# A change to a kernel

A Trainium2 kernel in raw Bass. Each change is traced through the code before it is run; then its result is given, and at the end why.

## The inputs

From the reference program:

~~~python
D_MODEL = 1024
BATCH = 1
SEQ = 256
DEPTH = 2
N_A_LAYERS = DEPTH // 2
N_B_LAYERS = DEPTH - N_A_LAYERS
A_HEADS = 4
A_QK_DIM = D_MODEL // 2 // A_HEADS
A_V_DIM = D_MODEL // A_HEADS
A_CHUNK = 64
GATE_SOFTCAP = 15.0
A_IN_DIM = 2 * A_HEADS * A_QK_DIM + 2 * A_HEADS * A_V_DIM + 2 * A_HEADS
B_GROUPS = ((128, 1), (512, 4), (2048, 16))
N_GROUPS = len(B_GROUPS)
B_HEAD_DIM = 64
B_HEADS = D_MODEL // B_HEAD_DIM
B_BLOCK = 128
REL_BUCKETS = 32
REL_MAX_DIST = 2048
D_FF = 2816
CONV_WIDTH = 3
EPS = 1e-6
kernel_name = "yoco_mlstm_dilated_attn_convffn"
_drawn_inputs = setup_inputs
def setup_inputs(seed: int = 0) -> dict:
    key = jax.random.key(seed)
    ks = jax.random.split(key, 20)
    f32 = jnp.float32
    nrm = lambda k, s, sc: jax.random.normal(k, s, f32) * sc
    att_w = N_GROUPS * B_HEADS * B_HEAD_DIM
    return {
        "x": nrm(ks[0], (BATCH, SEQ, D_MODEL), 1.0),
        "a_norm_g": 1.0 + nrm(ks[1], (N_A_LAYERS, D_MODEL), 0.02),
        "a_w_in": nrm(ks[2], (N_A_LAYERS, D_MODEL, A_IN_DIM), D_MODEL ** -0.5),
        "a_b_if": jnp.concatenate([nrm(ks[3], (N_A_LAYERS, A_HEADS), 0.1),
                                   3.0 + 3.0 * jax.random.uniform(ks[4], (N_A_LAYERS, A_HEADS), f32)], axis=-1),
        "a_hnorm_g": 1.0 + nrm(ks[5], (N_A_LAYERS, A_HEADS, A_V_DIM), 0.02),
        "a_w_out": nrm(ks[6], (N_A_LAYERS, A_HEADS * A_V_DIM, D_MODEL), (A_HEADS * A_V_DIM) ** -0.5),
        "kv_norm_g": 1.0 + nrm(ks[7], (D_MODEL,), 0.02),
        "w_kv": nrm(ks[8], (D_MODEL, 2 * att_w), D_MODEL ** -0.5),
        "b_norm_g": 1.0 + nrm(ks[9], (N_B_LAYERS, D_MODEL), 0.02),
        "b_w_q": nrm(ks[10], (N_B_LAYERS, D_MODEL, att_w), D_MODEL ** -0.5),
        "b_w_out": nrm(ks[11], (N_B_LAYERS, B_HEADS * B_HEAD_DIM, D_MODEL), (B_HEADS * B_HEAD_DIM) ** -0.5),
        "rel_bias": nrm(ks[12], (REL_BUCKETS, N_GROUPS * B_HEADS), 0.5),
        "f_norm_g": 1.0 + nrm(ks[13], (DEPTH, D_MODEL), 0.02),
        "f_w_up": nrm(ks[14], (DEPTH, D_MODEL, 2 * D_FF), D_MODEL ** -0.5),
        "f_conv_w": nrm(ks[15], (DEPTH, CONV_WIDTH, 2 * D_FF), CONV_WIDTH ** -0.5),
        "f_conv_b": nrm(ks[16], (DEPTH, 2 * D_FF), 0.01),
        "f_w_down": nrm(ks[17], (DEPTH, D_FF, D_MODEL), D_FF ** -0.5),
        "final_norm_g": 1.0 + nrm(ks[18], (D_MODEL,), 0.02),
    }
def setup_inputs(seed=0):
    import zlib
    import numpy as np
    out = dict(_drawn_inputs(seed))
    spreads = {}
    factors = {'a_hnorm_g': 4.619,
     'kv_norm_g': 8.0,
     'b_norm_g': 8.0,
     'f_norm_g': 2.861,
     'f_conv_b': 5.929,
     'final_norm_g': 2.901}
    for name, (base, spread) in spreads.items():
        noise = np.random.default_rng([zlib.crc32(name.encode()), seed]).standard_normal(out[name].shape)
        drawn = base * np.exp(spread * noise) if base else spread * noise
        out[name] = __import__('jax').numpy.asarray(drawn.astype(out[name].dtype))
    for name, factor in factors.items():
        out[name] = (out[name] * factor).astype(out[name].dtype)
    return out
~~~

## The kernel

This version passes the check below. Parts that the changes do not touch are left out, as marked.

~~~python
from contextlib import ExitStack
import concourse.bass as bass
import numpy as np
from concourse import mybir
P = 128
D = 1024
S = 256
KD = D // P
NT = S // P
CW = 256
SLOT = KD * CW
RING = 3
AH, DK, DV = 4, 128, 256
FF = 2816
KF = FF // P
PAIRS = FF // CW
NG, BH, DH = 3, 16, 64
HB = CW // DH
NHB = BH // HB
EPS = 1e-6
CAP = 15.0
BUCKETS, MAXD = 32, 2048
GROUPS = ((128, 1), (512, 4), (2048, 16))
DIST = 384
MASKED = -1e30
DOWN_K = ((0, 8), (8, 16), (16, 22))
U_IN, U_AOUT = 0, 12
U_UP0, U_DOWN0 = 16, 38
U_QKV, U_BOUT = 50, 86
U_UP1, U_DOWN1 = 90, 112
U_END = 124
T_IN, T_AOUT = U_IN, U_AOUT
T_UP0, T_DOWN0 = 16, 38
T_QKV, T_BOUT = 42, 78
T_UP1, T_DOWN1 = 82, 104
E_UP0, E_QKV, E_UP1, E_END = 24, 68, 140, 184
WARM = 18
PIECE = 2
SHARE = 7
OB0, OB1 = ((4, 5), (0, 1), (2, 3), (4, 5)), ((0, 1), (2, 3), (4, 5), (0, 1))
HEAD_K = 6
Y_POOL = 5
FB = (2, 3, 0, 1)
PV_BANK = (5, 4)
V_A, V_KV, V_B, V_F0, V_F1, V_FIN, V_HN = range(0, 56, 8)
V_CONV = 56
V_END = V_CONV + 2 * 4 * 2 * KF
BODY = (("q", 1), ("k", 1), ("q", 2), ("k", 2), ("v", 0), ("v", 1), ("v", 2), ("q", 0), ("k", 0))
U_BODY = 52
F32 = mybir.dt.float32
F32R = mybir.dt.float32r
ALU = mybir.AluOpType
ACT = mybir.ActivationFunctionType
def distance_tables():
    dist = 255 - np.arange(DIST)
    exact = BUCKETS // 2
    d = np.maximum(dist, 0)
    ratio = np.log(np.maximum(d, 1) / exact) / np.log(MAXD / exact)
    large = np.minimum(exact + (ratio * (BUCKETS - exact)).astype(np.int64), BUCKETS - 1)
    bucket = np.where(d < exact, d, large)
    onehot = (bucket[None, :] == np.arange(BUCKETS)[:, None]).astype(np.float32)
    mask = np.stack([np.where((dist >= 0) & (dist % dil == 0) & (dist <= win), 0.0, MASKED)
                     for win, dil in GROUPS]).astype(np.float32)
    group = np.repeat(np.eye(NG, dtype=np.float32), BH, axis=1)
    return onehot, mask, group
def build(nc, xT, vectors, b_if, a_w_in, a_w_out, w_kv, b_w_q, b_w_out, rel_bias, f_w_up,
          f_w_down, onehot, mask, group, out):
    ctx = ExitStack()
    with ctx:
        sems = {}
        def sem(name):
            sems[name] = ctx.enter_context(nc.semaphore(name))
            return sems[name]
        at = [(int(nc.sbuf_base) + 63) // 64 * 64]
        def place(name, shape, dt=F32, arena=None):
            cur = at if arena is None else arena
            n = 4
            for s in shape[1:]:
                n *= s
            t = nc.alloc_sbuf_tensor_at(name, shape, dt, offset=cur[0])
            cur[0] += (n + 63) // 64 * 64
            return t
        raw = [place(f"raw{s}", [P, SLOT]) for s in range(RING)]
        whi = [place(f"whi{s}", [P, KD, CW], F32R) for s in range(RING)]
        wlo = [place(f"wlo{s}", [P, KD, CW], F32R) for s in range(RING)]
        X = place("X", [P, KD, S])
        xsA = place("xsA", [P, KD, 2, S], F32R)
        xsB = place("xsB", [P, KD, 2, S], F32R)
        ident = place("ident", [P, P])
        ones = place("ones", [P, P])
        vcols = place("vcols", [P, V_END])
        acc = place("acc", [P, S])
        sqf = place("sqf", [P, S])
        rstd = place("rstd", [P, S + NT])
        bif = place("bif", [AH, 2])
        epsc = place("epsc", [P, 1])
        onec = place("onec", [P, 1])
        wroot = place("wroot", [P, 1])
        base = at[0]
        ar = [base]
        hm = place("hm", [P, AH, 2, S], F32, ar)
        hsq = place("hsq", [P, AH, 2, S], F32, ar)
        wg = place("wg", [P, KD, 2 * AH], F32, ar)
        wg4 = place("wg4", [P, KD, 4, 32], F32R, ar)
        gtmp = place("gtmp", [64, S], F32, ar)
        qk_at = ar[0]
        qT = place("qT", [P, AH, S], F32, ar)
        kT = place("kT", [P, AH, S], F32, ar)
        Vm = place("Vm", [P, NT, AH * DV], F32, ar)
        sig = place("sig", [P, KD, S], F32, ar)
        gz = place("gz", [AH, 2, S], F32, ar)
        gt = place("gt", [AH, 2, S], F32, ar)
        gp = place("gp", [AH, S], F32, ar)
        gl = place("gl", [AH, S], F32, ar)
        gn = place("gn", [AH, S], F32, ar)
        gc = place("gc", [AH, S], F32, ar)
        gm = place("gm", [AH, S], F32, ar)
        gd = place("gd", [AH, S], F32, ar)
        gx = place("gx", [AH, S], F32, ar)
        gones = place("gones", [AH, S], F32, ar)
        sel = place("sel", [64, AH, P], F32, ar)
        selr = place("selr", [64, AH, P], F32R, ar)
        gmx = place("gmx", [64, 2, S], F32R, ar)
        bv = place("bv", [NG * BH, DIST], F32, ar)
        oh = place("oh", [BUCKETS, DIST], F32, ar)
        mk = place("mk", [NG, DIST], F32, ar)
        gs = place("gs", [NG, NG * BH], F32, ar)
        rb = place("rb", [BUCKETS, NG * BH], F32, ar)
        cS = place("cS", [P, NT, AH], F32, ar)
        EE = place("EE", [P, AH, 384], F32, ar)
        SD = place("SD", [P, AH, 384], F32, ar)
        EB = place("EB", [P, AH, S], F32, ar)
# ... lines 133 to 140 left out
        QT = place("QT", [P, NG, 2, S], F32, ar)
        KT = place("KT", [P, NG, 2, S], F32, ar)
        Vh = place("Vh", [P, NT, NG, CW], F32R, ar)
        Vl = place("Vl", [P, NT, NG, CW], F32R, ar)
        PTh = place("PTh", [P, HB, NG, 3, P], F32R, ar)
        PTl = place("PTl", [P, HB, NG, 3, P], F32R, ar)
        Bi = place("Bi", [P, 2, NG, S], F32, ar)
        SB = place("SB", [P, 2, NG * S], F32, ar)
# ... lines 149 to 156 left out
        Y = place("Y", [P, KD, S], F32, ar)
        assert at[0] <= nc.sbuf_usable_end
        bank = [ctx.enter_context(nc.psum_tensor(f"bank{b}", [P, 512], F32)) for b in range(3)]
        s_ps = ctx.enter_context(nc.psum_tensor("banks345", [P, 1536], F32))
        t_ps = ctx.enter_context(nc.psum_tensor("banks67", [P, 1024], F32))
# ... lines 162 to 165 left out
        def sq(q):
            return sqf[:, :] if q == 8 * 5 - 1 else bank[6 + q % 2][:, 0:S]
        bvd = nc.dram_tensor("bias_by_distance", (NG * BH, DIST), F32, kind="Internal")
        raw_in = [sem(f"raw_in{s}") for s in range(RING)]
        hi_done = [sem(f"hi_done{s}") for s in range(RING)]
        lo_done = [sem(f"lo_done{s}") for s in range(RING)]
        w_used = [sem(f"w_used{s}") for s in range(RING)]
        x_in = [sem("x_in0"), sem("x_in1")]
        first_in, first_hi = [[sem(f"{n}{u}") for u in range(2)] for n in ("first_in", "first_hi")]
# ... lines 175 to 215 left out
        block = ctx.enter_context(nc.Block())
        def rnd(n, i=0, step=0):
            return n // RING + i * (step // RING) if step else n // RING
        def ge(eng, s, v):
            if not (isinstance(v, int) and v <= 0):
                eng.wait_ge(s, v)
        def col(c):
            return vcols[:, c:c + 1]
        def head_out(hb, h, part):
            rows = slice((h % 2) * DH, (h % 2 + 1) * DH)
            dst = aTs[rows, bass.ds(hb * 2 + h // 2, 1), part, :]\
                .rearrange("p a (b t) -> p (a b) t", b=NT)
            src = bank[PV_BANK[h // 2]][rows, (h % 2) * S:(h % 2 + 1) * S]\
                .rearrange("p (b t) -> p b t", b=NT)[:, :, ::-1]
            return dst, src
        def n_v(n):
            last, j = divmod(n - U_BODY, 27)
            return last * 18 + 2 * (j - 4)
        def head_of(s):
            return 2 * (s // 4) + s % 2, s // 2 % 2
        def score_out(s):
            w = NG * P * (1 + s // 2 % 2)
            c = s % 2 * (768 if s // 2 % 2 else 512)
            return s_ps[:, c:c + w]
        def in_bank(t):
            return 5 if t == 3 else t % 3
        def qkv_bank(u, c, prologue):
            return 5 if prologue and 2 * u + c == 3 else (2 * u + c) % 3
        def conv_col(layer, tap, ch):
            return vcols[:, bass.ds(ch + (V_CONV + (4 * layer + tap) * 2 * KF), 1)]
        @block.sync
        def _(sp):
            def load(n, i, step, src, nk):
                s = n % RING
                if n >= RING:
                    sp.wait_ge(lo_done[s], rnd(n, i, step))
                sp.dma_start(raw[s][:, 0:nk * CW].rearrange("p (k c) -> p k c", c=CW),
                             src).then_inc(raw_in[s], 16)
            def cols(w, c):
                return w.rearrange("(k p) n -> p k n", p=P)[:, :, bass.ds(c, CW)]
# ... lines 256 to 262 left out
            for half in range(2):
                ks = slice(4 * half, 4 * half + 4)
                sp.dma_start(raw[1][:, half * SLOT // 2:(half + 1) * SLOT // 2]
                             .rearrange("p (k c) -> p k c", c=CW), cols(w_in, CW)[:, ks, :])\
                    .then_inc(raw_in[1] if half else first_in[1], 16)
            for u in range(2, 12):
                if u == 4:
                    sp.wait_ge(share_lo, 1)
                load(U_IN + u, 0, 0, cols(w_in, u * CW), KD)
            for u in range(4):
                load(U_AOUT + u, 0, 0, cols(a_w_out[0], u * CW), KD)
            def ffn(layer, u_up, u_down):
                w = f_w_up[layer]
                def pair(n, i, step, p):
                    load(n, i, step, cols(w, p * CW), KD)
                    load(n + 1, i, step, cols(w, p * CW + FF), KD)
# ... lines 279 to 284 left out
                with sp.Fori(0, 4) as i:
                    for j, (k0, k1) in enumerate(DOWN_K):
                        load(u_down + j, i, 3, wd[:, k0:k1, bass.ds(i * CW, CW)], k1 - k0)
            ffn(0, U_UP0, U_DOWN0)
            def block_unit(n, i, step, hb, kind, g):
                w = b_w_q[0] if kind == "q" else w_kv
                load(n, i, step, cols(w, hb * CW + (g + NG * (kind == "v")) * D), KD)
# ... lines 292 to 300 left out
            ffn(1, U_UP1, U_DOWN1)
            for done, n, k0, k1 in ((yn_done, 2, 0, 2), (yn_done, Y_POOL, 2, Y_POOL),
                                    (yp_done, 2, Y_POOL, Y_POOL + 2),
                                    (yp_done, KD - Y_POOL, Y_POOL + 2, KD)):
                sp.wait_ge(done, n)
                sp.dma_start(out[:, k0:k1, :], Y[:, k0:k1, :]).then_inc(y_out, 16)
            sp.wait_ge(y_out, 16 * 4)
            sp.wait_ge(bv_out, 16)
        @block.gpsimd
        def _(pool):
            g = nc.gpsimd
            g.memset(epsc[:], EPS).then_inc(consts, 1)
            g.memset(ones[:], 1.0).then_inc(consts, 1)
            g.memset(wg4[:, :, :, :].bitcast(F32), 0.0).then_inc(consts, 1)
            g.memset(ident[:], 0.0).then_inc(consts, 1)
            g.memset(gmx[:, :, :].bitcast(F32), 0.0).then_inc(consts, 1)
            g.memset(sel[:], 0.0).then_inc(consts, 1)
            g.memset(onec[:], 1.0).then_inc(consts, 1)
            g.memset(gones[:], 1.0).then_inc(consts, 1)
            pool.wait_ge(consts, 8)
            g.affine_select(out=ident[:], in_=ident[:], compare_op=ALU.not_equal, fill=1.0, base=0,
                            pattern=[[-1, P]], channel_multiplier=1).then_inc(consts, 1)
            for base_ in (0, -32):
                g.affine_select(out=sel[:], in_=sel[:], compare_op=ALU.not_equal, fill=1.0,
                                base=base_, pattern=[[-1, AH], [0, P]], channel_multiplier=1)\
                    .then_inc(consts, 1)
                pool.wait_ge(consts, 10 if base_ == 0 else 11)
            g.tensor_copy(selr[:, :, :], sel[:, :, :]).then_inc(consts, 1)
            def lo(n, i=0, step=0, k0=0):
                s = n % RING
                pool.wait_ge(hi_done[s], rnd(n, i, step) + 1)
                for ka in range(k0 - k0 % PIECE, KD, PIECE):
                    kb, ka = ka + PIECE, max(ka, k0)
                    o = g.tensor_tensor(wlo[s][:, ka:kb, :], raw[s][:, ka * CW:kb * CW]
                                        .rearrange("p (k c) -> p k c", c=CW),
                                        whi[s][:, ka:kb, :].bitcast(F32), ALU.subtract)
                o.then_inc(lo_done[s], 1)
            for n in range(U_IN, 6):
                if n % RING:
                    lo(n, k0=SHARE if n == 1 else 0)
            pool.wait_ge(dm_exp, 2 * AH)
            g.affine_select(out=EE[:, :, 0:S], in_=EE[:, :, 0:S], compare_op=ALU.is_ge, fill=0.0,
                            base=0, pattern=[[0, AH], [1, S]], channel_multiplier=-1)\
                .then_inc(dm_done, 1)
            g.affine_select(out=EE[:, :, S:384], in_=EE[:, :, S:384], compare_op=ALU.is_ge,
                            fill=0.0, base=0, pattern=[[0, AH], [1, P]], channel_multiplier=-1)\
                .then_inc(dm_done, 1)
            with pool.Fori(0, (U_END - 7) // RING) as i:
                for n in (7, 8):
                    lo(n, i, RING)
            pool.wait_ge(rstd_done, 5)
            for k in range(Y_POOL, KD):
                pool.wait_ge(yg_done, k - Y_POOL + 1)
                g.tensor_tensor(Y[:, k, :], Y[:, k, :], rstd[:, 0:S], ALU.mult)\
                    .then_inc(yp_done, 1)
        @block.scalar
        def _(act):
            a = nc.scalar
            def hi(n, i=0, step=0, k0=0, k1=KD):
                s = n % RING
                act.wait_ge(raw_in[s], (rnd(n, i, step) + 1) * 16)
                if n >= RING:
                    act.wait_ge(w_used[s], rnd(n, i, step))
                o = a.activation(whi[s][:, k0:k1, :], raw[s][:, k0 * CW:k1 * CW]
                                 .rearrange("p (k c) -> p k c", c=CW), ACT.Copy)
                if k1 == KD:
                    o.then_inc(hi_done[s], 1)
            def gained(k, sets):
                for dst, gain in sets:
                    a.activation(dst[:, bass.ds(k, 1), 0, :], X[:, bass.ds(k, 1), :], ACT.Copy,
                                 scale=vcols[:, bass.ds(k + gain, 1)]).then_inc(xhi_done, 1)
            def squared(k, q):
                a.activation(sq(q), X[:, bass.ds(k, 1), :].rearrange("p a t -> p (a t)"),
                             ACT.Square).then_inc(sq_done, 1)
            def post(k, q, sets, i=0, dq=0):
                act.wait_ge(x_new, q + i * dq + (1 - KD))
                act.wait_ge(acc_done, q + i * dq - 1)
                gained(k, sets)
                squared(k, q)
            def warm_root():
                a.activation(wroot[:, :], epsc[:, :], ACT.Sqrt).then_inc(warm, 1)
            def root_of(s, width, b):
                act.wait_ge(ss_done, s + 1)
                if s:
                    act.wait_ge(rstd_done, s)
                a.activation(rstd[:, 0:width], bank[b][:, 0:width], ACT.Sqrt, bias=epsc[:, 0:1],
                             scale=1.0 / D).then_inc(root_done, 1)
            def gate(k):
                act.wait_ge(ev_done, 16 + k + 1)
                a.activation(sig[:, k, :], sig[:, k, :], ACT.Sigmoid).then_inc(sig_done, 1)
            def m_hi(k):
                act.wait_ge(hg_done, k + 1)
                a.activation(xsB[:, k, 0, :], hm[:, k // 2, k % 2, :], ACT.Copy)\
                    .then_inc(mhi_done, 1)
            act.dma_start(vcols[:, :], vectors).then_inc(v_in, 16)
            act.wait_ge(consts, 1)
            warm_root()
            act.wait_ge(v_in, 16)
            for half in range(2):
# ... lines 400 to 402 left out
                if half == 0:
                    act.wait_ge(first_in[0], 16)
                    a.activation(whi[0][:, 0:4, :], raw[0][:, 0:4 * CW]
                                 .rearrange("p (k c) -> p k c", c=CW), ACT.Copy)\
                        .then_inc(first_hi[0], 1)
            hi(0, k0=4)
            squared(0, 0)
            squared(1, 1)
            act.wait_ge(first_in[1], 16)
            a.activation(whi[1][:, 0:4, :], raw[1][:, 0:4 * CW]
                         .rearrange("p (k c) -> p k c", c=CW), ACT.Copy).then_inc(first_hi[1], 1)
            for k in (2, 3):
                act.wait_ge(acc_done, k - 1)
                squared(k, k)
            act.dma_start(wg[:, :, :], a_w_in[0].rearrange("(k p) n -> p k n", p=P)
                          [:, :, 12 * CW:12 * CW + 2 * AH]).then_inc(g_in, 16)
            hi(1, k0=4)
            for k in range(4, KD):
                act.wait_ge(acc_done, k - 1)
                squared(k, k)
            act.dma_start(bif[:, :], b_if).then_inc(g_in, 16)
            hi(2)
            root_of(0, S + NT, 7)
# ... lines 426 to 486 left out
            hi(14)
            def projected(u0, q0, sets):
                hi(u0 + 3)
                for u in range(4):
# ... lines 491 to 506 left out
                def first_tap(p, j):
                    g, c = divmod(j, 2)
                    act.wait_ge(ev_done, 4 * p + (e_up + j + 1))
                    ge(act, mul_done if g else silu_done, p + p0)
                    ch = p * 2 + (KF * g + c)
                    a.activation(cb[:, j, :], bank[FB[j]][:, 0:S], ACT.Identity,
                                 scale=conv_col(layer, 2, ch), bias=conv_col(layer, 3, ch))\
                        .then_inc(t1_done, 1)
                def h_hi(p):
                    act.wait_ge(mul_done, p + (p0 + 1))
                    a.activation(hs[:, bass.ds(p * 2, 2), 0, :], hb_, ACT.Copy)\
                        .then_inc(hhi_done, 1)
# ... lines 519 to 553 left out
            def block(i, step, last):
                n0 = U_BODY + (27 if last else 0)
                hb = NHB - 1 if last else i
                def load_bias(h):
                    src = bass.AP(bvd, (hb * HB + h) * DIST, [[1, P], [BH * DIST, NG], [1, S]])
                    act.dma_start(Bi[:, h % 2, :, :], src).then_inc(bi_in[h], 16)
                def soft(s):
                    h, tt = head_of(s)
                    w = NG * P * (1 + tt)
                    act.wait_ge(nmx_done, hb * 8 + (s + 1))
                    a.activation(SB[:, s % 2, 0:w], SB[:, s % 2, 0:w], ACT.Exp,
                                 bias=nmx[:, s:s + 1], accum_out=lsum[:, s:s + 1])\
                        .then_inc(exp_done, 1)
                def v_hi(j, c):
                    if c:
                        act.wait_ge(w_used[(n0 + j) % RING], rnd(n0 + j, i, step) + 1)
                    else:
                        act.wait_ge(tile_done, hb * 9 + (T_QKV + 2 + j + 1))
                    a.activation(Vh[:, c, BODY[j][1], :], bank[(2 * (2 + j) + c) % 3][:, 0:S],
                                 ACT.Copy, scale=rstd[:, S + c:S + c + 1]).then_inc(vhi_done, 1)
                def p_hi(s):
                    h, tt = head_of(s)
                    act.wait_ge(tr_done, hb * 8 + (s + 1))
                    a.activation(PTh[:, h, :, tt:2 * tt + 1, :],
                                 t_ps[:, 0:NG * (1 + tt) * P]
                                 .rearrange("p (g b q) -> p g b q", g=NG, b=1 + tt), ACT.Copy)\
                        .then_inc(pthi_done, 1)
                def a_hi(h):
                    act.wait_ge(pv_done, hb * 2 + (h // 2 + 1))
                    a.activation(*head_out(hb, h, 0), ACT.Copy).then_inc(ahi_done, 1)
# ... lines 584 to 586 left out
                for j in range(4):
                    hi(n0 + j + 3, i, step)
                soft(0)
                for m in range(7):
# ... lines 591 to 595 left out
                    p_hi(m)
                    if m:
                        h0 = (m + 1) % 2 * (KD // 2)
                        hi(n0 + 4 + (m - 1) // 2 + 3, i, step, h0, h0 + KD // 2)
                if not last:
                    hi(n0 + 7 + 3, i, step)
                p_hi(7)
                a_hi(0)
                a_hi(1)
                a_hi(2)
                a_hi(3)
                if not last:
                    hi(n0 + 8 + 3, i, step)
            hi(U_QKV + 3)
            root_of(2, S + NT, 7)
            hi(U_QKV + 4)
            act.wait_ge(rstd_done, 3)
            with act.Fori(0, NHB - 1) as i:
                block(i, 9, False)
            block(0, 0, True)
            projected(U_BOUT, 24, ((xsB, V_F1),))
            ffn(1, U_UP1, E_UP1, U_DOWN1, 32, (), 3)
            for k in range(Y_POOL, KD):
                a.activation(Y[:, k, :], X[:, k, :], ACT.Copy, scale=col(V_FIN + k))\
                    .then_inc(yg_done, 1)
            root_of(4, S, 6)
        @block.vector
        def _(dve):
            v = nc.vector
            def lo(n, i=0, step=0, k0=0, k1=KD):
                if n % RING or n >= U_END:
                    return
                dve.wait_ge(hi_done[0], rnd(n, i, step) + 1)
                o = v.tensor_tensor(wlo[0][:, k0:k1, :],
                                    raw[0][:, k0 * CW:k1 * CW].rearrange("p (k c) -> p k c", c=CW),
                                    whi[0][:, k0:k1, :].bitcast(F32), ALU.subtract)
                if k1 == KD:
                    o.then_inc(lo_done[0], 1)
            def acc_clear(q):
                if q:
                    dve.wait_ge(ss_done, q // 8)
                v.memset(acc[:, :], 0.0).then_inc(acc_zero, 1)
                dve.wait_ge(acc_zero, q // 8 + 1)
            def gained(k, x0, sets, i=0, dq=0):
                for m, (dst, gain) in enumerate(sets):
                    dve.wait_ge(xhi_done, x0 + m + 1 + i * (dq * len(sets)))
                    v.scalar_tensor_tensor(dst[:, bass.ds(k, 1), 1, :], X[:, bass.ds(k, 1), :],
                                           vcols[:, bass.ds(k + gain, 1)],
                                           dst[:, bass.ds(k, 1), 0, :].bitcast(F32),
                                           ALU.mult, ALU.subtract).then_inc(xlo_done, 1)
            def added(q, i=0, dq=0):
                dve.wait_ge(sq_done, q + i * dq + 1)
                ge(dve, acc_done, q + i * dq)
                v.tensor_tensor(acc[:, :], acc[:, :], sq(q), ALU.add)\
                    .then_inc(acc_done, 1)
            def post(k, q, x0, sets, i=0, dq=0):
                gained(k, x0, sets, i, dq)
                if q < 8 * 5 - 1:
                    added(q, i, dq)
            def gated(k):
                dve.wait_ge(sig_done, k + 1)
                dve.wait_ge(hn_done, k // 2 + 1)
                hk = hm[:, k // 2, k % 2, :]
                v.scalar_tensor_tensor(hk, hk, col(V_HN + k), sig[:, k, :], ALU.mult, ALU.mult)\
                    .then_inc(hg_done, 1)
            def m_lo(k):
                dve.wait_ge(mhi_done, k + 1)
                v.tensor_tensor(xsB[:, k, 1, :], hm[:, k // 2, k % 2, :],
                                xsB[:, k, 0, :].bitcast(F32), ALU.subtract).then_inc(mlo_done, 1)
            def rstd_of(s, width):
                dve.wait_ge(root_done, s + 1)
                v.reciprocal(rstd[:, 0:width], rstd[:, 0:width]).then_inc(rstd_done, 1)
                dve.wait_ge(rstd_done, s + 1)
            def complete(c, m, n, i=0, step=0):
                if c:
                    dve.wait_ge(w_used[n % RING], rnd(n, i, step) + 1)
                else:
                    dve.wait_ge(tile_done, m + 1)
            def residual(k, c, m, n, b, i=0, step=0):
                complete(c, m, n, i, step)
                xk = X[:, bass.ds(k, 1), :].rearrange("p a t -> p (a t)")
                v.tensor_tensor(xk, xk, bank[b][:, 0:S], ALU.add).then_inc(x_new, 1)
            acc_clear(0)
            dve.wait_ge(v_in, 16)
            for half in range(2):
# ... lines 681 to 683 left out
                if half == 0:
                    dve.wait_ge(first_hi[0], 1)
                    v.tensor_tensor(wlo[0][:, 0:4, :], raw[0][:, 0:4 * CW]
                                    .rearrange("p (k c) -> p k c", c=CW),
                                    whi[0][:, 0:4, :].bitcast(F32), ALU.subtract)\
                        .then_inc(first_lo, 1)
            lo(0, k0=4)
            for k0, k1, done in ((0, 4, first_hi[1]), (4, SHARE, hi_done[1])):
                added(k0 // 2)
                added(k0 // 2 + 1)
                dve.wait_ge(done, 1)
                o = v.tensor_tensor(wlo[1][:, k0:k1, :], raw[1][:, k0 * CW:k1 * CW]
                                    .rearrange("p (k c) -> p k c", c=CW),
                                    whi[1][:, k0:k1, :].bitcast(F32), ALU.subtract)
            o.then_inc(share_lo, 1)
            for k in range(4, KD):
                added(k)
            rstd_of(0, S + NT)
            dve.wait_ge(wgh_done, 1)
            v.tensor_tensor(wg4[:, :, 2:4, 0:AH], wg[:, :, :].rearrange("p k (j h) -> p k j h", j=2),
                            wg4[:, :, 0:2, 0:AH].bitcast(F32), ALU.subtract).then_inc(wgl_done, 1)
            def head_done(h):
                dve.wait_ge(den_abs, h + 1)
                v.tensor_tensor(den[:, h, :], den[:, h, :], EB[:, h, :], ALU.max)\
                    .then_inc(dmax_done, 1)
                dve.wait_ge(dmax_done, h + 1)
                v.reciprocal(den[:, h, :], den[:, h, :]).then_inc(dinv_done, 1)
                dve.wait_ge(dinv_done, h + 1)
                dve.wait_ge(num_done, h + 1)
                v.tensor_tensor(hm[:, h, :, :],
                                bank[3 + h][:, :].rearrange("p (c t) -> p c t", c=2),
                                den[:, h:h + 1, :].to_broadcast([P, 2, S]), ALU.mult)\
                    .then_inc(hm_done, 1)
            def head_normed(h):
                dve.wait_ge(hroot_done, h // 2 + 1)
                v.reciprocal(hrs[:, h, :], hroot[:, h, :]).then_inc(hrs_done, 1)
                dve.wait_ge(hrs_done, h + 1)
                v.tensor_tensor(hm[:, h, :, :], hm[:, h, :, :],
                                hrs[:, h:h + 1, :].to_broadcast([P, 2, S]), ALU.mult)\
                    .then_inc(hn_done, 1)
            for u in range(12):
# ... lines 725 to 736 left out
                if u == 3:
# ... lines 738 to 752 left out
                    dve.wait_ge(gseq, 5)
                    v.tensor_tensor(gd[:, :], gn[:, :], gm[:, :], ALU.subtract).then_inc(gseq, 1)
                    dve.wait_ge(gseq, 5)
                    v.tensor_copy(gmx[0:AH, 0, :], gm[:, :]).then_inc(gmx_hi, 1)
                    dve.wait_ge(gmx_hi, 1)
                    v.tensor_tensor(gmx[32:32 + AH, 0, :], gm[:, :], gmx[0:AH, 0, :].bitcast(F32),
                                    ALU.subtract).then_inc(gmx_lo, 1)
                    dve.wait_ge(gates_done, 1)
                    v.tensor_copy(gmx[0:AH, 1, :], gx[:, :]).then_inc(gmx_hi, 1)
                    dve.wait_ge(gmx_hi, 2)
                    v.tensor_tensor(gmx[32:32 + AH, 1, :], gx[:, :], gmx[0:AH, 1, :].bitcast(F32),
                                    ALU.subtract).then_inc(gmx_lo, 1)
                if u == 5:
                    dve.wait_ge(ct_done, 1)
                    v.tensor_copy(cS[:, :, :].rearrange("p s h -> p (s h)"),
                                  bank[4][:, 0:NT * AH]).then_inc(cs_done, 1)
                    dve.wait_ge(cs_done, 1)
                    for h in range(AH):
                        dve.wait_ge(mb_done, 2 * (h // 2) + 2)
                        m = bank[5 + h // 2][:, (h % 2) * S:(h % 2 + 1) * S]
                        v.tensor_scalar(EE[:, h, 0:S], m, cS[:, 0, h:h + 1], 0.0,
                                        ALU.subtract, ALU.max).then_inc(ee_done, 1)
                        v.tensor_scalar(EE[:, h, S:384], m[:, P:S], cS[:, 1, h:h + 1], 0.0,
                                        ALU.subtract, ALU.max).then_inc(ee_done, 1)
                if u == 6:
                    for h in range(AH):
# ... lines 779 to 788 left out
                for c in range(2):
                    if (u, c) in ((7, 0), (7, 1), (8, 0), (9, 0)):
                        head_done(((7, 0), (7, 1), (8, 0), (9, 0)).index((u, c)))
                    if (u, c) in ((8, 1), (9, 1), (10, 0), (10, 1)):
                        head_normed(((8, 1), (9, 1), (10, 0), (10, 1)).index((u, c)))
                    t = 2 * u + c
                    complete(c, T_IN + u, U_IN + u)
                    ps = bank[in_bank(t)][:, 0:S]
                    if u < 2:
                        o = v.tensor_tensor(qT[:, 2 * u + c, :], ps, rstd[:, 0:S], ALU.mult)
                    elif u < 4:
                        o = v.tensor_tensor(kT[:, 2 * (u - 2) + c, :], ps, rstd[:, 0:S], ALU.mult)
                    elif u < 8:
                        o = v.tensor_scalar(Vm[:, c, (u - 4) * CW:(u - 3) * CW], ps,
                                            rstd[:, S + c:S + c + 1], None, ALU.mult)
                    else:
                        o = v.tensor_tensor(sig[:, 2 * (u - 8) + c, :], ps, rstd[:, 0:S], ALU.mult)
                    o.then_inc(ev_done, 1)
            for k in (4, 6):
                gated(k)
                gated(k + 1)
                m_lo(k)
                m_lo(k + 1)
            def outproj(u0, t0, q0, x0, sets, banks):
                acc_clear(q0)
                for u in range(4):
                    for c in range(2):
                        residual(2 * u + c, c, t0 + u, u0 + u, banks[u][c])
                    if u == 1:
                        lo(u0 + 3)
                        lo(u0 + 4)
                    for c in range(2):
                        dve.wait_ge(x_new, q0 + 2 * u + c + 1 - KD)
                        post(2 * u + c, q0 + 2 * u + c, x0 + 2 * u + c, sets)
            outproj(U_AOUT, T_AOUT, 8, 8, ((xsA, V_F0),), OB0)
            def ffn(layer, u_up, t_up, u_down, t_down, q0, x0, sets, s):
                f0, p0 = 4 * PAIRS * layer, PAIRS * layer
                def scaled(p, j, n, i, step):
                    g, c = divmod(j, 2)
                    complete(c, p * 2 + (t_up + g), n + g, i, step)
                    u = bank[FB[j]][:, 0:S]
                    v.tensor_tensor(u, u, rstd[:, 0:S], ALU.mult).then_inc(ev_done, 1)
                def taps(p, j):
                    g, c = divmod(j, 2)
                    dve.wait_ge(t1_done, 4 * p + (f0 + j + 1))
                    v.scalar_tensor_tensor(cb[:, j, 1:S], bank[FB[j]][:, 0:S - 1],
                                           conv_col(layer, 1, p * 2 + (KF * g + c)),
                                           cb[:, j, 1:S], ALU.mult, ALU.add).then_inc(cA_done, 1)
                    dve.wait_ge(cA_done, 4 * p + (f0 + j + 1))
                    v.scalar_tensor_tensor(cb[:, j, 2:S], bank[FB[j]][:, 0:S - 2],
                                           conv_col(layer, 0, p * 2 + (KF * g + c)),
                                           cb[:, j, 2:S], ALU.mult, ALU.add).then_inc(cB_done, 1)
                def product(p):
                    dve.wait_ge(silu_done, p + (p0 + 1))
                    dve.wait_ge(cB_done, 4 * p + (f0 + 4))
                    v.tensor_tensor(hb_, gb, cb[:, 2:4, :], ALU.mult).then_inc(mul_done, 1)
                def h_lo(p):
                    dve.wait_ge(hhi_done, p + (p0 + 1))
                    v.tensor_tensor(hs[:, bass.ds(2 * p, 2), 1, :], hb_,
                                    hs[:, bass.ds(2 * p, 2), 0, :].bitcast(F32), ALU.subtract)\
                        .then_inc(hlo_done, 1)
                def pair(n, p, i, step, first):
                    lo(n + 2, i, step)
                    if first:
                        rstd_of(s, S)
# ... lines 854 to 858 left out
                    taps(p, 0)
                    lo(n + 3, i, step)
                    if not first:
                        h_lo(p - 1)
# ... lines 863 to 875 left out
                def column(i, n, ii, step, last):
                    lo(n + 2, ii, step)
                    lo(n + 3, ii, step)
                    m = 6 if last else 0
                    for c in range(2):
                        residual(i * 2 + c, c, i + t_down, n + 2, 4 + c, ii, step)
                    if not last:
                        lo(n + 4, ii, step)
                    for c in range(2):
                        dve.wait_ge(x_new, q0 + m + c + 1 - KD + ii * (0 if last else 2))
                        post(i * 2 + c, q0 + m + c, x0 + (m + c) * len(sets), sets, ii,
                             0 if last else 2)
                    if last:
                        lo(n + 4)
                with dve.Fori(0, 3) as i:
                    column(i, u_down, i, 3, False)
# ... lines 892 to 894 left out
            def block(i, step, last):
                n0 = U_BODY + (27 if last else 0)
                hb = NHB - 1 if last else i
                def evac(j, c):
                    if j < 7 or not last:
                        read_qkv(n0 + j, i, step, hb * 9 + (2 + j), 2 + j, c, *BODY[j])
                def biased(s):
                    h, tt = head_of(s)
# ... lines 903 to 918 left out
                def normed(s):
                    w = NG * P * (1 + head_of(s)[1])
                    dve.wait_ge(exp_done, hb * 8 + (s + 1))
                    v.reciprocal(linv[:, s:s + 1], lsum[:, s:s + 1]).then_inc(linv_done, 1)
                    dve.wait_ge(linv_done, hb * 8 + (s + 1))
                    v.tensor_scalar(SB[:, s % 2, 0:w], SB[:, s % 2, 0:w], linv[:, s:s + 1], None,
                                    ALU.mult).then_inc(p_done, 1)
                def p_lo(s):
                    h, tt = head_of(s)
                    dve.wait_ge(pthi_done, hb * 8 + (s + 1))
                    v.tensor_tensor(PTl[:, h, :, tt:2 * tt + 1, :],
                                    t_ps[:, 0:NG * (1 + tt) * P]
                                    .rearrange("p (g b q) -> p g b q", g=NG, b=1 + tt),
                                    PTh[:, h, :, tt:2 * tt + 1, :].bitcast(F32), ALU.subtract)\
                        .then_inc(ptlo_done, 1)
                def a_lo(h):
                    dve.wait_ge(ahi_done, hb * HB + (h + 1))
                    dst, src = head_out(hb, h, 1)
                    v.tensor_tensor(dst, src, head_out(hb, h, 0)[0].bitcast(F32), ALU.subtract)\
                        .then_inc(alo_done, 1)
                for j in range(4):
                    lo(n0 + j + 2, i, step)
                    evac(j, 0)
                    evac(j, 1)
                biased(0)
                for m in range(7):
                    normed(m)
                    biased(m + 1)
                    if m:
                        h0 = (m + 1) % 2 * (KD // 2)
                        lo(n0 + 4 + (m - 1) // 2 + 2, i, step, h0, h0 + KD // 2)
                    evac(4 + m // 2, m % 2)
                    p_lo(m)
                normed(7)
                evac(7, 1)
                p_lo(7)
                a_lo(0)
                a_lo(1)
                evac(8, 0)
                a_lo(2)
                a_lo(3)
                evac(8, 1)
            def read_qkv(n, i, step, m, u, c, kind, g):
                complete(c, m + T_QKV, n, i, step)
                ps = bank[qkv_bank(u, c, n < U_BODY)][:, 0:S]
                if kind == "q":
                    o = v.scalar_tensor_tensor(
                        QT[:, g, c, :].rearrange("p (a t) -> p a t", a=NT)[:, :, ::-1],
                        ps.rearrange("p (a t) -> p a t", a=NT), DH ** -0.5,
                        rstd[:, 0:S].rearrange("p (a t) -> p a t", a=NT), ALU.mult, ALU.mult)
                elif kind == "k":
                    o = v.tensor_tensor(KT[:, g, c, :], ps, rstd[:, 0:S], ALU.mult)
                else:
                    dve.wait_ge(vhi_done, (n_v(n) + c + 1) + (i * 6 if step else 0))
                    o = v.scalar_tensor_tensor(Vl[:, c, g, :], ps, rstd[:, S + c:S + c + 1],
                                               Vh[:, c, g, :].bitcast(F32), ALU.mult, ALU.subtract)
                o.then_inc(ev_done, 1)
            lo(U_QKV + 2)
            rstd_of(2, S + NT)
            for u in range(2):
                if u:
                    lo(U_QKV + u + 2)
                for c in range(2):
                    read_qkv(U_QKV + u, 0, 0, u, u, c, "qk"[u], 0)
            with dve.Fori(0, NHB - 1) as i:
                block(i, 9, False)
            block(0, 0, True)
# ... lines 986 to 988 left out
            for k in range(Y_POOL):
                v.scalar_tensor_tensor(Y[:, k, :], X[:, k, :], col(V_FIN + k), rstd[:, 0:S],
                                       ALU.mult, ALU.mult).then_inc(yn_done, 1)
        @block.tensor
        def _(pe):
            t_ = nc.tensor
            def three(ps, hi_w, lo_w, hi_x, lo_x, first, last):
                t_.matmul(ps, hi_w, hi_x, start=first, stop=False)
                t_.matmul(ps, hi_w, lo_x, start=False, stop=False)
                return t_.matmul(ps, lo_w, hi_x, start=False, stop=last)
            def unit(n, xs, banks, i=0, step=0, ks=(0, KD), ktot=KD, wait_bank=(), k_wait=None,
                     part=None, token_major=False):
                s = n % RING
                if n:
                    pe.wait_ge(lo_done[s], rnd(n, i, step) + 1)
                k0, k1 = ks
                order = [(k, c) for k in range(k0, k1) for c in range(2)] if k_wait else \
                    [(k, c) for c in range(2) for k in range(k0, k1)]
                if part:
                    order = [(k, c) for k, c in order if part[0] <= k < part[1]]
                for k, c in order:
                    if k_wait and c == 0:
                        k_wait(k)
                    if k == k0 and c < len(wait_bank) and wait_bank[c] is not None:
                        ge(pe, *wait_bank[c])
                    cs = slice(c * P, (c + 1) * P)
                    first, last = k == 0, k == ktot - 1
                    kk = k - k0
                    if token_major:
                        ps = bank[banks[c]][:, 0:CW]
                        t_.matmul(ps, xs[:, k, 0, cs], whi[s][:, kk, :], start=first, stop=False)
                        t_.matmul(ps, xs[:, k, 0, cs], wlo[s][:, kk, :], start=False, stop=False)
                        mm = t_.matmul(ps, xs[:, k, 1, cs], whi[s][:, kk, :], start=False,
                                       stop=last)
                    else:
                        mm = three(bank[banks[c]][:, 0:S], whi[s][:, kk, cs], wlo[s][:, kk, cs],
                                   xs[:, k, 0, :], xs[:, k, 1, :], first, last)
                    if (k, c) == order[-1] and k == k1 - 1:
                        mm.then_inc(w_used[s], 1)
                    elif last:
                        mm.then_inc(tile_done, 1)
            def sums(s, b, tokens):
                pe.wait_ge(acc_done, 8 * (s + 1))
                mm = t_.matmul(bank[b][:, 0:S], ones[:], acc[:, :], start=True, stop=True)
                if tokens:
                    for tt in range(NT):
                        mm = t_.matmul(bank[b][:, S + tt:S + tt + 1], acc[:, tt * P:(tt + 1) * P],
                                       ones[:, 0:1], start=True, stop=True)
                mm.then_inc(ss_done, 1)
            def first_wait(k):
                pe.wait_ge(xlo_done, k + 1)
                if k == 0:
                    pe.wait_ge(first_lo, 1)
                elif k == 4:
                    pe.wait_ge(lo_done[0], 1)
            pe.wait_ge(consts, 2)
            for _ in range(WARM):
                t_.matmul(bank[4][:, 0:P], ones[:], ones[:], start=True, stop=True)
            for u in range(12):
# ... lines 1048 to 1116 left out
                if u in (7, 9):
                    for h in (0, 1) if u == 7 else (2, 3):
# ... lines 1119 to 1122 left out
                        if h % 2:
                            mm.then_inc(hss_done, 1)
            def outproj(u0, e0, xs, k_wait, q0, banks, begun):
                if not begun:
                    unit(u0, xs, banks[0], k_wait=k_wait, part=(0, HEAD_K))
                pe.wait_ge(ev_done, e0)
                unit(u0 + 1, xs, banks[1], part=(0, HEAD_K))
                unit(u0, xs, banks[0], k_wait=k_wait, part=(HEAD_K, KD))
                unit(u0 + 1, xs, banks[1], part=(HEAD_K, KD))
                unit(u0 + 2, xs, banks[2])
                unit(u0 + 3, xs, banks[3], wait_bank=[(x_new, q0 - KD + c + 1) for c in range(2)])
            def ffn(u_up, f0, u_down, p0, xs, x0, q0, s):
                def pair(n, p, i, step, first):
                    for g in range(2):
                        if first:
                            waits = [(x_new, q0 - KD - 3 + 2 * g + c) for c in range(2)]
                        else:
                            waits = [(cB_done, 4 * p + (f0 - 4 + 2 * g + c + 1)) for c in range(2)]
                        unit(n + g, xs, FB[2 * g:2 * g + 2], i, step, wait_bank=waits,
                             k_wait=(lambda k: pe.wait_ge(xlo_done, x0 + k + 1))
                             if first and not g else None)
                        if first and not g:
                            sums(s, 6, False)
# ... lines 1146 to 1158 left out
            def tile_of(n, i, step, ev, u, c, kind, k_wait=None, midway=None):
                s = n % RING
                if c == 0:
                    pe.wait_ge(lo_done[s], rnd(n, i, step) + 1)
                if n != U_QKV + 1:
                    pe.wait_ge(ev_done, ev + (c - 2))
# ... lines 1165 to 1181 left out
            def block(i, step, last):
                n0 = U_BODY + (27 if last else 0)
                hb = NHB - 1 if last else i
                def tile(j, c, midway=None):
                    if j < 7 or not last:
                        tile_of(n0 + j, i, step, hb * 18 + (E_QKV + 2 * (2 + j)), 2 + j, c,
                                BODY[j][0], midway=midway)
                    elif midway:
                        midway()
# ... lines 1191 to 1209 left out
                def turned(s):
                    tt = head_of(s)[1]
                    pe.wait_ge(p_done, hb * 8 + (s + 1))
                    if s:
                        pe.wait_ge(ptlo_done, hb * 8 + s)
                    for b in range(NG * (1 + tt)):
                        mm = t_.transpose(t_ps[:, b * P:(b + 1) * P],
                                          SB[:, s % 2, b * P:(b + 1) * P], ident[:])
                    mm.then_inc(tr_done, 1)
                def mixed(c, midway=None):
# ... lines 1220 to 1233 left out
                    mm.then_inc(pv_done, 1)
                def projected(k0, k1, midway=None):
                    s = U_BOUT % RING
                    pe.wait_ge(lo_done[s], rnd(U_BOUT) + 1)
                    pe.wait_ge(alo_done, HB * (NHB - 1))
                    pe.wait_ge(ev_done, E_UP1)
                    for k in range(k0, k1):
                        if midway and k == k0 + 2:
                            midway()
                        for c in range(2):
                            cs = slice(c * P, (c + 1) * P)
                            three(bank[c][:, 0:S], whi[s][:, k, cs], wlo[s][:, k, cs],
                                  aTs[:, k, 0, :], aTs[:, k, 1, :], k == 0, False)
# ... lines 1247 to 1282 left out
    def cols(a):
        return np.asarray(a).reshape(-1, P).T
# ... lines 1285 to 1298 left out
def kernel(**inputs):
    import concourse.bacc as bacc
    from concourse.bass_utils import run_bass_kernel_spmd
    nc = bacc.Bacc("TRN2", target_bir_lowering=False, num_devices=1)
    arrays = laid_out(inputs)
    args = [nc.dram_tensor(f"in_{n}", a.shape, mybir.dt.from_np(a.dtype), kind="ExternalInput").ap()
            for n, a in arrays.items()]
    out = nc.dram_tensor("out", (P, KD, S), F32, kind="ExternalOutput").ap()
    build(nc, *args, out)
    r = run_bass_kernel_spmd(nc, [{f"in_{n}": a for n, a in arrays.items()}], core_ids=[0])
    return np.ascontiguousarray(r.results[0]["out"].transpose(2, 1, 0).reshape(1, S, D))
~~~

## The check

Each version is built for the chip and then run in the instruction-level simulator with its race detector on. The run must end, and the outputs must be finite and agree with the reference within bounds. A version can fail by a data race, a semaphore race, a deadlock, NaN or inf, wrong values, a read of memory that it has not written, or a refusal by the build. The simulator fills memory that was never written with NaN and refuses most reads of bytes that still belong to an earlier tile.

## Change 1, to the kernel above

~~~diff
--- before.py
+++ after.py
@@ -81,21 +81,21 @@
             cur[0] += (n + 63) // 64 * 64
             return t
         raw = [place(f"raw{s}", [P, SLOT]) for s in range(RING)]
+        vcols = place("vcols", [P, V_END])
+        ident = place("ident", [P, P])
+        bif = place("bif", [AH, 2])
+        epsc = place("epsc", [P, 1])
         whi = [place(f"whi{s}", [P, KD, CW], F32R) for s in range(RING)]
+        onec = place("onec", [P, 1])
+        wroot = place("wroot", [P, 1])
         wlo = [place(f"wlo{s}", [P, KD, CW], F32R) for s in range(RING)]
         X = place("X", [P, KD, S])
+        acc = place("acc", [P, S])
+        sqf = place("sqf", [P, S])
+        ones = place("ones", [P, P])
+        rstd = place("rstd", [P, S + NT])
         xsA = place("xsA", [P, KD, 2, S], F32R)
         xsB = place("xsB", [P, KD, 2, S], F32R)
-        ident = place("ident", [P, P])
-        ones = place("ones", [P, P])
-        vcols = place("vcols", [P, V_END])
-        acc = place("acc", [P, S])
-        sqf = place("sqf", [P, S])
-        rstd = place("rstd", [P, S + NT])
-        bif = place("bif", [AH, 2])
-        epsc = place("epsc", [P, 1])
-        onec = place("onec", [P, 1])
-        wroot = place("wroot", [P, 1])
         base = at[0]
         ar = [base]
         hm = place("hm", [P, AH, 2, S], F32, ar)
@@ -335,9 +335,9 @@
                                         .rearrange("p (k c) -> p k c", c=CW),
                                         whi[s][:, ka:kb, :].bitcast(F32), ALU.subtract)
                 o.then_inc(lo_done[s], 1)
-            for n in range(U_IN, 6):
-                if n % RING:
-                    lo(n, k0=SHARE if n == 1 else 0)
+            lo(1, k0=SHARE)
+            lo(2)
+            lo(5)
             pool.wait_ge(dm_exp, 2 * AH)
             g.affine_select(out=EE[:, :, 0:S], in_=EE[:, :, 0:S], compare_op=ALU.is_ge, fill=0.0,
                             base=0, pattern=[[0, AH], [1, S]], channel_multiplier=-1)\
@@ -346,8 +346,7 @@
                             fill=0.0, base=0, pattern=[[0, AH], [1, P]], channel_multiplier=-1)\
                 .then_inc(dm_done, 1)
             with pool.Fori(0, (U_END - 7) // RING) as i:
-                for n in (7, 8):
-                    lo(n, i, RING)
+                lo(8, i, RING)
             pool.wait_ge(rstd_done, 5)
             for k in range(Y_POOL, KD):
                 pool.wait_ge(yg_done, k - Y_POOL + 1)
@@ -623,14 +622,15 @@
         def _(dve):
             v = nc.vector
             def lo(n, i=0, step=0, k0=0, k1=KD):
-                if n % RING or n >= U_END:
+                s = n % RING
+                if s == 2 or n >= U_END:
                     return
-                dve.wait_ge(hi_done[0], rnd(n, i, step) + 1)
-                o = v.tensor_tensor(wlo[0][:, k0:k1, :],
-                                    raw[0][:, k0 * CW:k1 * CW].rearrange("p (k c) -> p k c", c=CW),
-                                    whi[0][:, k0:k1, :].bitcast(F32), ALU.subtract)
+                dve.wait_ge(hi_done[s], rnd(n, i, step) + 1)
+                o = v.tensor_tensor(wlo[s][:, k0:k1, :],
+                                    raw[s][:, k0 * CW:k1 * CW].rearrange("p (k c) -> p k c", c=CW),
+                                    whi[s][:, k0:k1, :].bitcast(F32), ALU.subtract)
                 if k1 == KD:
-                    o.then_inc(lo_done[0], 1)
+                    o.then_inc(lo_done[s], 1)
             def acc_clear(q):
                 if q:
                     dve.wait_ge(ss_done, q // 8)
~~~

### Trace

1. Hunks in order.
 - Placement: `vcols`, `ident`, `bif`, `epsc`, `onec`, `wroot`, `acc`, `sqf`, `ones` and `rstd` move between `raw`, `whi`, `wlo`, `X` and `xsA`. Names and shapes are unchanged.
 - Pool prologue: the loop over `range(U_IN, 6)` becomes `lo(1, k0=SHARE)`, `lo(2)`, `lo(5)`, which drops unit 4.
 - Pool loop: `for n in (7, 8)` becomes `lo(8, i, RING)`, which drops units 7, 10, ..., 121.
 - Vector `lo`: below `U_END`, the early return now applies only to slot 2. Slots 0 and 1 use `hi_done[s]`, `raw[s]`, `whi[s]`, `wlo[s]` and `lo_done[s]`.

2. Placement. Every `place` call without an arena advances `at[0]` by its size rounded up to 64 bytes. The same tensors are placed before `base = at[0]`, so `base` and the arenas keep their values. Could a tensor overlap another? No: the cursor only advances, and every start is a multiple of 64, which suits 4-byte elements. This hunk closes.

3. Legality of the moved subtract. `v.tensor_tensor(wlo[s][:, k0:k1, :], raw[s]..., whi[s]....bitcast(F32), ALU.subtract)` reads two SBUF inputs, both from partition 0, and writes SBUF. The same form already runs on the vector engine for slot 0, and for part of slot 1 under `share_lo`. The Trainium skill's Vector page asks that two SBUF inputs start in the same quadrant; they do.

4. First trips in slot 1. Unit 1: vector writes k 0..6 with `share_lo`, Pool writes k 7 and makes `lo_done[1]` 1. Unit 4 is now for vector, in the `u in range(12)` loop whose calls lie in left-out lines. Could two engines' increments of `lo_done[1]` be unordered? A vector `lo(4)` waits `hi_done[1] >= 2`. `hi(4)` waits `raw_in[1] >= 32`, and `load(4)` waits `lo_done[1] >= 1`, which is Pool's increment. The chain orders the two. Overwriting `wlo[1]` is held back by `hi`, which waits `w_used[1]`.

5. Slot 2 on Pool. Units 2 and 5, then 8 + 3·i for i = 0..38 (117 // 3 = 39), end at 122. `lo_done[2]` is complete, and none of its increments comes from vector.

6. The burden now falls on vector: each slot-1 unit 4, 7, ..., 121 needs a `lo` call whose `n % 3` is 1. Formerly a call with such an n did nothing, and a missing one did no harm. Does each printed schedule contain the calls?
 - `outproj`: `lo(u0 + 3)`, `lo(u0 + 4)`; for 12 these are units 15 and 16, the latter slot 1.
 - `pair`: `lo(n + 2)` and `lo(n + 3)` per two units, so every unit is covered.
 - `column`: `lo(n + 2)`, `lo(n + 3)`, `lo(n + 4)` per three units, so every unit is covered there too.
 - The `u in range(12)` calls are left out, so nothing rests on them.

7. The attention block. Before it, `lo(U_QKV + 2)` is unit 52 (slot 1), and `lo(U_QKV + u + 2)` with u = 1 is 53. Inside, n0 = 52 with step 9:
 - `for j in range(4): lo(n0 + j + 2, i, step)` gives 54, 55, 56, 57.
 - `if m: ... lo(n0 + 4 + (m - 1) // 2 + 2, i, step, h0, h0 + KD // 2)`, m = 1..6, gives 58, 58, 59, 59, 60, 60. The odd m has h0 = 0 and the even m has h0 = 4, where `k1 == KD` and the increment fires.
 
 That is seven units, 54 to 60, while a trip consumes nine. The printed tail after the m loop is `normed(7)`, `evac(7, 1)`, `p_lo(7)`, `a_lo` calls and `evac(8, ...)`, with no `lo`. Units 61 (n0 + 9) and 62 (n0 + 10) get no call.

8. Slots of the uncalled units: 62 % 3 = 2, Pool's. 61 % 3 = 1, now vector's. Does the next trip call it? Trip i = 1 starts at n0 + 2 + 9 = 63. So 61 is called in neither trip. Lines of `biased` are left out; no printed line shows a `lo` there, and the printed pattern spaces the splits outside it. Scalar does prepare 61: m = 5 and 6 give `hi(n0 + 4 + 2 + 3)` = 61 in two halves.

9. Semaphore values. After unit 58, the slot-1 units are 1, 4, ..., 58, twenty of them, so `lo_done[1]` is 20 at most. In trip 1, `tile_of` with n = 52, step 9 and c = 0 executes `pe.wait_ge(lo_done[s], rnd(n, i, step) + 1)` = 17 + 3 + 1 = 21.

10. Could any later increment satisfy 21? The next vector call on slot 1 is j = 1 of trip 1, unit 64. Before it in program order stand `lo(63)`, `evac(0, 0)` and `evac(0, 1)`. `evac(0, 0)` calls `read_qkv`, whose `complete(0, ...)` waits `tile_done`, which tensor raises only after tile 61 is computed. Tensor waits for 21, and vector waits for tensor. Independently, `load(64)` on sync waits `lo_done[1] >= rnd(64)` = 21, so unit 64 cannot even be loaded. Pool no longer touches slot 1. The cycle is closed.

11. Other places. The last block (n0 = 79) covers 81 to 87 in print. Unit 88, slot 1, would depend on left-out lines after the block; that is reached only later. Finite wrong values or a stale `wlo[1]` read do not come first, because tensor's wait stops it before it reads.

12. Weighing. Placement, Pool's slot 2 and the handover at unit 4 close. The missing split of unit 61 is certain on every schedule, and it blocks tensor, vector and sync. The forecast is a hang in the second trip of the attention loop, with tensor waiting for `lo_done[1]` to reach 21.

Verdict before the run: it deadlocks (chance of passing: 4 in 100).

### Result

The version deadlocked.

~~~text
DeadlockException: Deadlock detected!
simulate(): machine quiescent with 10 timeline(s) still parked — deadlock:
  Core 0: DVE waits for PE, PE waits for DVE.
  The program has branches, so an instruction said to be still to come may never run.
  Core 0: DVE is stuck at I-2893 (TensorScalarPtr, kernel.py:965): tile_done (Sem132) is 53 and must be >= 54. PE I-5709 (Matmult, kernel.py:998) adds 1 on each pass of its loop, and PE is stuck in that loop at I-7965; 30 more instructions would add to it.
  Core 0: PE is stuck at I-7965 (FusedRegOps, just before kernel.py:996): lo_done1 (Sem107) is 20 and must be >= 21. DVE I-2899 (TensorTensor, kernel.py:629) adds 1 on each pass of its loop, and DVE is stuck in that loop at I-2893; 7 more instructions would add to it.
  Core 0: SP is stuck at I-285 (DMACopy, kernel.py:252): lo_done1 (Sem107) is 20 and must be >= 21. DVE I-2899 (TensorTensor, kernel.py:629) adds 1 on each pass of its loop, and DVE is stuck in that loop at I-2893; 7 more instructions would add to it.
  Core 0: PL is stuck at I-502 (TensorTensor, kernel.py:334): hi_done2 (Sem105) is 21 and must be >= 22. ACT I-1234 (Activa
~~~

## Trying a fix

Steps 7 to 10 found it: vector never splits unit 61, so PE and SP see `lo_done1` 20, not 21; DVE's `tile_done` stays 53. PL's line is cut. Block must split `n0 + 9`, covering 88 too; unit 91, likely also uncalled, needs its split in the first `pair`.

~~~diff
--- before.py
+++ after.py
@@ -849,4 +849,6 @@
                         .then_inc(hlo_done, 1)
                 def pair(n, p, i, step, first):
+                    if first:
+                        lo(n + 1, i, step)
                     lo(n + 2, i, step)
                     if first:
@@ -951,4 +953,5 @@
                     p_lo(m)
                 normed(7)
+                lo(n0 + 7 + 2, i, step)
                 evac(7, 1)
                 p_lo(7)
~~~

The block's new call splits 61, 70, 79 and, in the last block, 88, after scalar's second half of that unit and before tensor needs it. In the first `pair`, unit 17 returns early as slot 2 and 91 is split. The risks are a left-out call that already splits 91, which would count twice, and the scalar order around `lo(n + 3)` in `column`, first active for slot 1 in layer 1. Passing is likely. Chance of passing: 80 in 100.

The patched version passed the check.

The run confirms that the patched version passes; it was not run on a chip. The patch cures the fault by supplying missing splits, and slot 1 stays on vector. That unit 91 lacked a split is a guess about left-out lines, and no run tested that hunk or the one in `block` alone. The call in `block` could also follow `evac(7, 1)`, since tensor needs its unit only afterwards.

## Why change 1 failed

The deciding rule comes from the code: whichever engines split a slot's units, its `lo_done` must be incremented once per unit. Before the change, Pool's `for n in (7, 8): lo(n, i, RING)` split every slot-1 unit from 7 on, whatever vector's schedule skipped. A chip would hang too: the Trainium skill's hang page lists unsatisfiable semaphore waits as a cause.

The trace in hindsight. Steps 7 to 10 decided it and hold.

Step 6 claims too much where it says of `pair` "so every unit is covered": in layer 1 `pair` starts at 90 and calls 92 and 93, while the printed `outproj`, given 86, calls 89 and 90, so 91 (slot 1) has no printed call. The patched version adds `lo(n + 1, i, step)` in the first `pair`.

Step 8 rested partly on the left-out lines of `biased`; the result settles that none supplies 61. Step 11 left unit 88 open; the patched version supplies it by `lo(n0 + 7 + 2, i, step)`.

To carry over. When per-slot work moves from an engine that loops over every unit to one that calls it from hand-written schedules, list the unit numbers those calls produce, across loop trips and phase boundaries, and look for one that the old filter made harmless to skip.
